# A change to a kernel

A Trainium2 kernel in Tile. Each change is traced through the code before it is run; then its result is given, and at the end why.

## The inputs

From the reference program:

~~~python
D_MODEL = 1024
BATCH = 1
SEQ = 1024
DEPTH = 2
MEM_LEN = 256
N_MIXERS = 4
GROUP_WIDTH = D_MODEL // N_MIXERS
HEAD_DIM = 64
GROUP_HEADS = GROUP_WIDTH // HEAD_DIM
Q_BLOCK = 128
RET_CHUNK = 128
RET_THETA = 10000.0
CONV_WIDTH = 4
LRU_C = 8.0
RWKV_W_RANK = 64
RWKV_A_RANK = 64
RWKV_V_RANK = 32
RWKV_G_RANK = 128
RWKV_GN_EPS = 64e-5
XATTN_HEADS = 4
XATTN_HEAD_DIM = D_MODEL // XATTN_HEADS
D_FF = 4 * D_MODEL
NORM_EPS = 1e-6
FOX_WIDTH = 3 * GROUP_WIDTH + GROUP_HEADS
LRU_WIDTH = 2 * GROUP_WIDTH
RWKV_WIDTH = 3 * GROUP_WIDTH + RWKV_W_RANK + RWKV_A_RANK + RWKV_G_RANK
RET_WIDTH = 4 * GROUP_WIDTH
FOX_OFF = 0
LRU_OFF = FOX_OFF + FOX_WIDTH
RWKV_OFF = LRU_OFF + LRU_WIDTH
RET_OFF = RWKV_OFF + RWKV_WIDTH
IN_WIDTH = RET_OFF + RET_WIDTH
kernel_name = 'hybrid_parallel_heads_decoder'
F32 = jnp.float32
~~~

The reference program's inputs, by name, type and shape:

~~~text
x: float32 [1, 1024, 1024]
mem: float32 [1, 256, 1024]
norm_mix_pre: float32 [2, 1024]
norm_mix_post: float32 [2, 1024]
norm_xa_pre: float32 [2, 1024]
norm_xa_post: float32 [2, 1024]
norm_mem: float32 [2, 1024]
norm_mlp_pre: float32 [2, 1024]
norm_mlp_post: float32 [2, 1024]
w_in: float32 [2, 1024, 3332]
w_out: float32 [2, 1024, 1024]
fox_f_bias: float32 [2, 4]
lru_conv_w: float32 [2, 4, 256]
lru_conv_b: float32 [2, 256]
lru_ra_w: float32 [2, 4, 64, 64]
lru_ra_b: float32 [2, 256]
lru_ri_w: float32 [2, 4, 64, 64]
lru_ri_b: float32 [2, 256]
lru_lambda: float32 [2, 256]
rwkv_mu: float32 [2, 1024]
rwkv_w0: float32 [2, 256]
rwkv_w2: float32 [2, 64, 256]
rwkv_a0: float32 [2, 256]
rwkv_a2: float32 [2, 64, 256]
rwkv_g2: float32 [2, 128, 256]
rwkv_k_k: float32 [2, 256]
rwkv_k_a: float32 [2, 256]
rwkv_r_k: float32 [2, 4, 64]
rwkv_gn_w: float32 [2, 256]
rwkv_gn_b: float32 [2, 256]
rwkv_v0: float32 [1, 256]
rwkv_v1: float32 [1, 256, 32]
rwkv_v2: float32 [1, 32, 256]
ret_gn_w: float32 [2, 256]
xa_wq: float32 [2, 1024, 1024]
xa_wk: float32 [2, 1024, 1024]
xa_wv: float32 [2, 1024, 1024]
xa_wo: float32 [2, 1024, 1024]
mlp_w1: float32 [2, 1024, 4096]
mlp_w2: float32 [2, 4096, 1024]
~~~

## The kernel

This version passes the check below. Parts that the changes do not touch are left out, as marked.

~~~python
from contextlib import ExitStack
import concourse.bass as bass
import concourse.tile as tile
from concourse import mybir
F32 = mybir.dt.float32
F32R = mybir.dt.float32r
BF16 = mybir.dt.bfloat16
AF = mybir.ActivationFunctionType
ALU = mybir.AluOpType
AX = mybir.AxisListType
PSUM = bass.MemoryType.PSUM
DRAM = bass.MemoryType.DRAM
D = 1024
S = 1024
MEM = 256
L = 2
G = 256
FF = 4096
EPS = 1e-6
GN_EPS = 64e-5
NT = S // 128
PP = {}
XN = 2
LAG = 2
N0, N1, LRU_N, RET0 = 3, 3, 3, 20
def _pp_layout():
    off = 0
    for name, n in (
        ("mu", 8), ("w0", 2), ("a0", 2), ("k_k", 2), ("k_a", 2), ("r_k", 2), ("v0", 2),
        ("conv_w", 8), ("conv_b", 2), ("ra_b", 2), ("ri_b", 2), ("lam", 2), ("ret_w", 2),
        ("gn_w", 4), ("gn_b", 4), ("f_b", 4),
    ):
        PP[name] = (off, n)
        off += n
    return off
NPP = _pp_layout()
def seq(*gens):
    for g in gens:
        yield from g
def alternate(*gens):
    gens = list(gens)
    while gens:
        gens = [g for g in gens if next(g, gens) is not gens]
        yield
class Kern:
    def __init__(self, ctx, tc, I, out):
        self.tc = tc
        self.nc = tc.nc
        self.I = I
        self.out = out
        pool = lambda name, **kw: ctx.enter_context(tc.tile_pool(name=name, **kw))
        self.cst = pool("cst", bufs=1)
        self.sm = pool("sm", bufs=2)
        self.big = pool("big", bufs=1)
        self.ps = pool("ps", bufs=1, space=PSUM)
        self.dr = pool("dr", bufs=1, space=DRAM)
        self.n = 0
        self.regctx = None
        self.nb = {"h": 16, "r": 16, "wr": 2, "wh": 5, "wl": 5, "x": 2, "xs": 2, "g": 2}
        self.npb = {"d": 2, "u": 4, "r": 2}
    def nm(self, s):
        self.n += 1
        return f"{s}_{self.n}"
    def open_region(self, name):
        if self.regctx is not None:
            self.regctx.close()
        self.regctx = ExitStack()
        self.reg = self.regctx.enter_context(self.tc.tile_pool(name=self.nm("reg" + name), bufs=1, reuse_waits="tile"))
    def slot(self, tag, shape=(128, 1024), dtype=F32, name="t"):
        return (self.reg if tag == "r" else self.big).tile(list(shape), dtype, name=self.nm(name), tag=tag, bufs=self.nb[tag])
    def psum(self, tag, shape=(128, 512), name="p"):
        full = self.ps.tile([128, 512], F32, name=self.nm(name), tag="ps_" + tag, bufs=self.npb[tag])
        n = 1
        for s in shape[1:]:
            n *= s
        ap = full[0:shape[0], 0:n]
        if len(shape) == 3:
            ap = ap.rearrange("p (a b) -> p a b", a=shape[1])
        elif len(shape) == 4:
            ap = ap.rearrange("p (a b c) -> p a b c", a=shape[1], b=shape[2])
        return ap
    def small(self, shape, tag, bufs=2):
        return self.sm.tile(list(shape), F32, name=self.nm(tag), tag=tag, bufs=bufs)
    def dram(self, shape, name):
        return self.dr.tile(list(shape), F32, name=self.nm(name), tag=self.nm("d" + name))
    def dma(self, out, in_):
        return self.nc.sync.dma_start(out, in_)
    def consts(self):
        nc = self.nc
        self.ident = self.cst.tile([128, 128], F32, name="ident")
        self.dma(self.ident, self.I["ident"])
        self.identb = self.cst.tile([128, 128], BF16, name="identb")
        nc.vector.tensor_copy(self.identb, self.ident)
        cm = self.slot("xs", (128, 128), name="cm")
        self.dma(cm, self.I["cmask"])
        self.cmaskb = self.cst.tile([128, 128], BF16, name="cmaskb")
        nc.vector.tensor_copy(self.cmaskb, cm)
        self.neghalf = self.cst.tile([128, 16], F32, name="neghalf")
        nc.vector.memset(self.neghalf, -0.5)
        self.pp = self.cst.tile([128, L, NPP], F32, name="pp")
        self.dma(self.pp, self.I["pp"].rearrange("l p n -> p l n"))
        self.pd = self.cst.tile([128, L, 24], F32, name="pd")
        pp, pd = self.pp, self.pd
        def col(name):
            o, n = PP[name]
            return pp[:, :, o:o + n]
        for i, name in enumerate(("w0", "a0", "v0", "ra_b", "ri_b", "ret_w")):
            nc.vector.tensor_scalar(pd[:, :, 2 * i:2 * i + 2], col(name), 0.5, None, ALU.mult)
        nc.vector.tensor_scalar(pd[:, :, 12:14], col("k_a"), -1.0, 1.0, ALU.mult, ALU.add)
        nc.vector.tensor_scalar(pd[:, :, 16:24], col("mu"), -1.0, 1.0, ALU.mult, ALU.add)
        lam = col("lam")
        t = self.small([128, L, 2], "lam0", 1)
        nc.scalar.activation(t, lam, AF.Abs)
        nc.scalar.activation(t, t, AF.Exp, scale=-1.0)
        nc.scalar.activation(t, t, AF.Ln, bias=1.0)
        m = self.small([128, L, 2], "lam1", 1)
        nc.vector.tensor_scalar(m, lam, 0.0, None, ALU.min)
        nc.vector.tensor_tensor(m, m, t, ALU.subtract)
        nc.vector.tensor_scalar(pd[:, :, 14:16], m, -2.0, None, ALU.mult)
    def par(self, l, name, i, rows=slice(0, 128)):
        o, n = PP[name]
        return self.pp[rows, l, o + i:o + i + 1]
    def half(self, l, name, i):
        o = 2 * ("w0", "a0", "v0", "ra_b", "ri_b", "ret_w").index(name)
        return self.pd[:, l, o + i:o + i + 1]
    def split(self, h, lo, src):
        self.nc.scalar.copy(h, src)
        self.nc.vector.tensor_tensor(lo, src, h, ALU.subtract)
    def wunit(self, src, n=1024, tags=("wh", "wl")):
        raw = self.slot("wr", name="wraw")
        self.dma(raw[:, 0:n], src)
        h = self.slot(tags[0], dtype=F32R, name="wh")
        lo = self.slot(tags[1], dtype=F32R, name="wl")
        self.split(h[:, 0:n], lo[:, 0:n], raw[:, 0:n])
        return h, lo
    def mm3(self, ps, wh, wl, xh, xl, first, last):
        mm = self.nc.tensor.matmul
        mm(ps, wh, xl, start=first, stop=False)
        mm(ps, wh, xh, start=False, stop=False)
        mm(ps, wl, xh, start=False, stop=last)
    def dense_fm_y(self, units, hT, evac, ahead=3):
        units = list(units)
        ws = [self.wunit(u) for _, u in units[0:ahead]]
        for i, (m, _) in enumerate(units):
            if i + ahead < len(units):
                ws.append(self.wunit(units[i + ahead][1]))
            wh, wl = (w.rearrange("p (k c) -> p k c", k=8) for w in ws[i])
            for half in (0, 1):
                ps = self.psum("d")
                for k in range(8):
                    xh, xl = hT[half][k // 2]
                    self.mm3(ps, wh[:, k], wl[:, k], xh[:, k % 2], xl[:, k % 2], k == 0, k == 7)
                    if k < 7:
                        yield
                evac(m, half, ps)
                yield
    def mm3m(self, ps, xh, xl, wh, wl, first, last):
        mm = self.nc.tensor.matmul
        mm(ps, xl, wh, start=first, stop=False)
        mm(ps, xh, wh, start=False, stop=False)
        mm(ps, xh, wl, start=False, stop=last)
    def dense_fm(self, units, hT, evac, group=4, halves=(0, 1), ws=None):
        units = list(units)
        for g0 in range(0, len(units), group):
            if ws is None or g0:
                ws = [self.wunit(u) for _, u in units[g0:g0 + group]]
            for half in halves:
                for j, (m, _) in enumerate(units[g0:g0 + group]):
                    wh, wl = (w.rearrange("p (k c) -> p k c", k=8) for w in ws[j])
                    ps = self.psum("d")
                    for k in range(8):
                        xh, xl = hT[half][k // 2]
                        self.mm3(ps, wh[:, k], wl[:, k], xh[:, k % 2], xl[:, k % 2], k == 0, k == 7)
                    evac(m, half, ps)
        return ws
    def rstd(self, ss, n, eps, k=1, ph=""):
        nc = self.nc
        t = self.small([128, max(k, 1)], "rs0" + ph, 3)
        nc.gpsimd.tensor_scalar(t[:, 0:k], ss, 1.0 / n, eps, ALU.mult, ALU.add)
        r = self.small([128, max(k, 1)], "rs1" + ph, 3)
        nc.gpsimd.tensor_tensor(r[:, 0:k], t[:, 0:k], self.neghalf[:, 0:k], ALU.pow)
        return r[:, 0:k]
    def gain(self, l, i):
        g = self.slot("g", name="gain")
        self.dma(g, self.I["gains"][l, i:i + 1, :].partition_broadcast(128))
        return g
    def new_hT(self, tag):
        r = []
        for half in range(2):
            r.append([
                tuple(self.slot(tag, (128, 2, 512), F32R, name="hT") for _ in range(2))
                for _ in range(4)
            ])
        return r
    def hT_half(self, tag):
        return [
            tuple(self.slot(tag, (128, 2, 512), F32R, name="hT") for _ in range(2))
            for _ in range(4)
        ]
    def scaled(self, x, g):
        nc = self.nc
        xs = self.slot("xs", name="xsn")
        ss = self.small([128, 1], "ssn", 3)
        nc.scalar.activation(xs, x, AF.Square, accum_out=ss)
        r = self.rstd(ss, D, EPS)
        nc.vector.scalar_tensor_tensor(xs, x, r, g, ALU.mult, ALU.mult)
        return xs
    def turn(self, xs, dst, c0, pst="u"):
        nc = self.nc
        for b in range(2):
            pt = self.psum(pst, (128, 4, 128), "pt")
            for j in range(4):
                k = 4 * b + j
                nc.tensor.transpose(pt[:, j, :], xs[:, k * 128:(k + 1) * 128], self.ident)
            for j in range(2):
                h, lo = dst(2 * b + j)
                self.split(h[:, :, c0:c0 + 128], lo[:, :, c0:c0 + 128], pt[:, 2 * j:2 * j + 2, :])
    def pre_norm(self, x, g, dst, c0):
        self.turn(self.scaled(x, g), dst, c0)
    def post_norm(self, ya, yb, x, g, pst="u"):
        nc = self.nc
        V = nc.vector
        ss = self.small([128, 2], "ssp", 3)
        jk = self.psum(pst, name="junk")
        nc.scalar.activation(jk, ya, AF.Square, accum_out=ss[:, 0:1])
        nc.scalar.activation(jk, yb, AF.Square, accum_out=ss[:, 1:2])
        s1 = self.small([128, 1], "ssq", 3)
        nc.gpsimd.tensor_tensor(s1, ss[:, 0:1], ss[:, 1:2], ALU.add)
        r = self.rstd(s1, D, EPS)
        for y, sl in ((ya, slice(0, 512)), (yb, slice(512, 1024))):
            V.tensor_tensor(y, y, g[:, sl], ALU.mult)
            V.scalar_tensor_tensor(x[:, sl], y, r, x[:, sl], ALU.mult, ALU.add)
    def turn_late(self, late, dst, tag, pst="u"):
        xs, tt = late.pop(0)
        half, c0 = tt // 4, (tt % 4) * 128
        if tt % 4 == 0:
            dst[half] = self.hT_half(tag)
        self.turn(xs, lambda kp: dst[half][kp], c0, pst)
    def load_x(self, xd, tt):
        x = self.slot("x", name="x")
        self.dma(x, xd[tt])
        return x
    def out_proj(self, w, src, gpost, gpre, xin, xout, tw, tag):
        ws = [[], []]
        def weights(n):
            for kp in range(4):
                u = self.wunit(w[n, kp], tags=("wh", "wl") if n == 0 else (tw, tw))
                ws[n].append(tuple(t.rearrange("p (k c) -> p k c", k=2) for t in u))
        weights(0)
        gp = gn = None
        dst, late = [None, None], []
        for half in range(2):
            ops, y0 = [], []
            for n in range(2):
                for j in range(4):
                    tt = 4 * half + j
                    if n == 0:
                        raw = self.slot("wr", (128, 8, 128), name="mraw")
                        for i in range(4):
                            self.dma(raw[:, 2 * i:2 * i + 2],
                                     src[i][:, :, 128 * tt:128 * tt + 128].rearrange("a p t -> p a t"))
                        mh, ml = (self.slot(tw, (128, 8, 128), F32R, name="mt") for _ in range(2))
                        self.split(mh, ml, raw)
                        ops.append((mh, ml))
                    elif ws[1] == []:
                        weights(1)
                        gp = self.gain(*gpost)
                        gn = self.gain(*gpre)
                    mh, ml = ops[j]
                    ps = self.psum("d" if n else "u")
                    for k in range(8):
                        wh, wl = ws[n][k // 2]
                        self.mm3m(ps, mh[:, k], ml[:, k], wh[:, k % 2], wl[:, k % 2], k == 0, k == 7)
                    if n == 0:
                        y0.append(ps)
                    else:
                        x = self.load_x(xin, tt)
                        self.post_norm(y0[j], ps, x, gp, "r")
                        self.dma(xout[tt], x)
                        late.append((self.scaled(x, gn), tt))
                    if len(late) > 2 or late and n == 0:
                        self.turn_late(late, dst, tag, "r")
        while late:
            self.turn_late(late, dst, tag, "r")
        return dst
    def first_norm(self):
        gn = self.gain(0, 0)
        xin = self.xd[0]
        dst = [None, None]
        for tt in range(NT):
            half, c0 = tt // 4, (tt % 4) * 128
            if tt % 4 == 0:
                dst[half] = self.hT_half("h")
            x = self.load_x(xin, tt)
            self.pre_norm(x, gn, lambda kp: dst[half][kp], c0)
        return dst
    def spill(self, dst, half, ps, st, scale=1.0):
        nc = self.nc
        if half == 0:
            st[0] = self.slot("xs", name="spl")
        nc.scalar.activation(st[0][:, 512 * half:512 * half + 512], ps, AF.Copy, scale=scale)
        if half == 1:
            self.dma(dst, st[0])
    def w_in_fm(self, l, units, hT, dsts, scale=1.0):
        nc = self.nc
        W = self.I["w_fm"]
        def evac(m, half, ps):
            st = self.slot("xs", (128, 512), name="spl")
            nc.scalar.activation(st, ps, AF.Copy, scale=scale)
            self.dma(dsts[m][:, 512 * half:512 * half + 512], st)
        yield from self.dense_fm_y([(i, W[l, m]) for i, m in enumerate(units)], hT, evac)
    def w_in_tm(self, hT, w, dst):
        nc = self.nc
        ws = [self.wunit(w[kp]) for kp in range(4)]
        ws = [tuple(t.rearrange("p (k c) -> p k c", k=2) for t in u) for u in ws]
        for tt in range(NT):
            half, c0 = tt // 4, (tt % 4) * 128
            ps = self.psum("d")
            for k in range(8):
                xh, xl = hT[half][k // 2]
                wh, wl = ws[k // 2]
                self.mm3m(ps, xh[:, k % 2, c0:c0 + 128], xl[:, k % 2, c0:c0 + 128], wh[:, k % 2], wl[:, k % 2],
                          k == 0, k == 7)
                if k < 7:
                    yield
            st = self.slot("xs", (128, 512), name="spt")
            nc.scalar.copy(st, ps)
            self.dma(dst[tt], st)
            yield
    def w_in_vf(self, l, hT, dst):
        nc = self.nc
        W = self.I["w_vf"]
# ... lines 333 to 337 left out
        for tt in range(NT):
            half, c0 = tt // 4, (tt % 4) * 128
            ps = self.psum("d", (128, 260))
            for k in range(8):
                xh, xl = hT[half][k // 2]
                wh, wl = ws[k]
                self.mm3m(ps, xh[:, k % 2, c0:c0 + 128], xl[:, k % 2, c0:c0 + 128], wh, wl, k == 0, k == 7)
                if k % 2:
                    yield
            st = self.slot("xs", (128, 260), name="spt")
            nc.scalar.copy(st, ps)
            self.dma(dst[tt], st)
            yield
    def q(self, shape=(128, 2, 256), name="rq", dtype=F32):
        return self.reg.tile(list(shape), dtype, name=self.nm(name), tag="q", bufs=32)
    def rwkv_setup(self, l, proj, vout, vfirst, mixd):
        st = dict(l=l, proj=proj, vout=vout, vfirst=vfirst, mixd=mixd)
        halo = self.small([128, 8, 1], f"halo{l}", 1)
        self.nc.vector.memset(halo, 0.0)
        M = self.small([128, 2, 64], "M", 2)
# ... lines 358 to 372 left out
    def rwkv_prep(self, st, qr, o):
        nc = self.nc
        V, A, P, T = nc.vector, nc.scalar, nc.gpsimd, nc.tensor
# ... lines 376 to 380 left out
        R = self.q
        BON = st["bon"]
# ... lines 383 to 415 left out
        A.activation(c2(cum), c2(cum), AF.Exp, scale=-1.0)
# ... lines 417 to 465 left out
        AR = [R((128, 4, 2, 64), name="AR") for _ in range(2)]
        BK = [R((128, 4, 2, 64), name="BK") for _ in range(2)]
# ... lines 468 to 500 left out
        X = [R((128, 4, 128), name="X") for _ in range(2)]
# ... lines 502 to 540 left out
    def rwkv_solve(self, st, o):
        nc = self.nc
        V, A, P, T = nc.vector, nc.scalar, nc.gpsimd, nc.tensor
        R = self.q
        Aa, td, qr = o["Aa"], o["td"], o["qr"]
        B = R((32, 2, 16, 16), name="Tb")
# ... lines 547 to 549 left out
        W = [R((128, 2, 2, 2, 64), name="W") for _ in range(2)]
# ... lines 551 to 608 left out
        flat = lambda ap: ap.rearrange("p a b -> p (a b)")
# ... lines 610 to 649 left out
    def rwkv_chain(self, st, o):
        nc = self.nc
        V, A, P, T = nc.vector, nc.scalar, nc.gpsimd, nc.tensor
        AR, Ar, X, Rs, W, AkV, pend = (o[n] for n in ("AR", "Ar", "X", "Rs", "W", "AkV", "pend"))
        M = st["M"]
        heads = [(ct, h, slice(64 * h, 64 * h + 64)) for ct in range(2) for h in range(2)]
        for c in range(4):
# ... lines 657 to 660 left out
            MP = self.small([128, 2, 64], "MP", 1)
            P.tensor_tensor(MP, M, pend[:, :, c:c + 1].to_broadcast([128, 2, 64]), ALU.mult)
            Z = self.small([128, 2, 64], "Z", 2)
# ... lines 664 to 682 left out
            M = st["M"] = Mn
            yield
    def rwkv_out(self, st, o):
        nc = self.nc
        V, A, P, T = nc.vector, nc.scalar, nc.gpsimd, nc.tensor
        l, qr = st["l"], o["qr"]
        c2 = lambda ap: ap.rearrange("p a b -> p (a b)")
        Y = o["AkV"]
# ... lines 691 to 716 left out
    def lru(self, l, proj, mixd):
        nc = self.nc
        V, A, P, T = nc.vector, nc.scalar, nc.gpsimd, nc.tensor
# ... lines 720 to 774 left out
    def ret(self, l, tmq, tmv, mixd):
        nc = self.nc
        V, A, P, T = nc.vector, nc.scalar, nc.gpsimd, nc.tensor
        H = lambda shape=(128, 512), name="re": self.q(shape, name)
# ... lines 779 to 877 left out
    def fox_gates(self, l, vfd):
        nc = self.nc
        V, A, P, T = nc.vector, nc.scalar, nc.gpsimd, nc.tensor
# ... lines 881 to 883 left out
        o, _ = PP["f_b"]
# ... lines 885 to 887 left out
        A.activation(e, e, AF.Exp, scale=-1.0)
        A.activation(e, e, AF.Ln, bias=1.0)
# ... lines 890 to 907 left out
    def fox(self, l, qkd, vfd, cd, mixd):
        nc = self.nc
        V, A, P, T = nc.vector, nc.scalar, nc.gpsimd, nc.tensor
        n = [0]
        def H(shape=(128, 1024), dtype=F32, name="fo"):
            n[0] += 1
            return self.slot("xgxg"[n[0] - 16] if 16 <= n[0] < 20 else "h", shape, dtype, name=name)
# ... lines 915 to 946 left out
        def row_max(h, b):
# ... lines 948 to 967 left out
            for j in range(4):
                T.transpose(pm[:, 128 * j:128 * j + 128], mc[:, j:j + 1], self.ident)
            bs = slice(512 * b, 512 * b + 512)
            A.copy(q2[96:97, bs], pm)
            V.tensor_tensor(q2[64:65, bs], pm, q2[96:97, bs], ALU.subtract)
            yield
        def values(ct, b):
            ot = self.q((128, 4, 2, 64), name="fot")
            for hh in range(2):
                h = 2 * ct + hh
                q1, q2, k1, k2 = qk[h]
                pT = []
                for kt in range(4 * b + 4):
                    pT.append(self.q((128, 512), name="fpt"))
                    q0 = max(0, 128 * kt - 512 * b)
                    ps = self.psum("u", (128, 512))
                    diag = kt >= 4 * b
                    ks, qs = slice(128 * kt, 128 * kt + 128), slice(512 * b + q0, 512 * b + 512)
                    T.matmul(ps[:, q0:512], k1[:, ks], q1[:, qs], start=True, stop=False)
                    T.matmul(ps[:, q0:512], k2[0:97, ks], q2[0:97, qs], start=False, stop=not diag)
                    if diag:
                        T.matmul(ps[:, q0:q0 + 128], self.cmaskb, self.identb, start=False, stop=True)
                    A.activation(pT[-1][:, q0:512], ps[:, q0:512], AF.Exp)
                    yield
                po = self.psum("u", (128, 4, 65))
                for j in range(4):
                    last = 4 * b + j
                    for kt in range(last + 1):
                        if kt % 4 == 3:
                            yield
                        T.matmul(po[:, j], pT[kt][:, 128 * j:128 * j + 128], vt[kt // 3][:, kt % 3, h],
                                 start=kt == 0, stop=kt == last)
                ri = self.small([128, 4, 1], "fri", 2)
                V.reciprocal(ri, po[:, :, 64:65])
                V.tensor_tensor(ot[:, :, hh], po[:, :, 0:64], ri.to_broadcast([128, 4, 64]), ALU.mult)
            py = self.psum("u", (128, 4, 128))
            for j in range(4):
                T.transpose(py[:, j], ot[:, j].rearrange("p a b -> p (a b)"), self.ident)
            ost = self.q((128, 512), name="fost")
            A.copy(ost, py.rearrange("p a b -> p (a b)"))
            self.dma(mixd[0][ct][:, 512 * b:512 * b + 512], ost)
        qk = [None] * 4
        for h in (0, 1):
            yield from load(h)
        yield "kv"
        for h in (2, 3):
            yield from load(h)
        rm = [[row_max(h, b) for b in range(2)] for h in range(4)]
        yield from seq(*rm[0], *rm[1])
        yield from alternate(seq(values(0, 0), values(0, 1)), seq(*rm[2], *rm[3]))
        yield from seq(values(1, 0), values(1, 1))
    def mem_kv(self, l, kd, vd):
        nc = self.nc
        V, A, P, T = nc.vector, nc.scalar, nc.gpsimd, nc.tensor
        gm = self.slot("xs", name="gain")
        self.dma(gm, self.I["gains"][l, 6:7, :].partition_broadcast(128))
        mT = [tuple(self.slot(tag, (128, 4, 256), F32R, name="mT") for tag in "xg") for _ in range(2)]
        for mt in range(2):
            x = self.slot("wr", name="mem")
            self.dma(x, self.I["mem"][128 * mt:128 * mt + 128])
            self.pre_norm(x, gm, lambda kp: tuple(t[:, 2 * (kp % 2):2 * (kp % 2) + 2, :] for t in mT[kp // 2]),
                          128 * mt)
        yield
        ws = [self.wunit(self.I["xa_wk"][l, m]) for m in range(3)]
        for m in range(8):
            if m + 3 < 8:
                ws.append(self.wunit(self.I["xa_wk"][l, m + 3]))
            wh, wl = (w.rearrange("p (k c) -> p k c", k=8) for w in ws[m])
            ps = self.psum("d", (128, 256))
            for k in range(8):
                xh, xl = mT[k // 4]
                self.mm3(ps, wh[:, k], wl[:, k], xh[:, k % 4], xl[:, k % 4], k == 0, k == 7)
                if k % 2:
                    yield
            st = self.slot("xs", (128, 256), name="kst")
            A.copy(st, ps)
            self.dma(kd[m // 4][:, m % 4], st)
        for n in range(2):
            ws = [self.wunit(self.I["xa_wv"][l, n, kp]) for kp in range(4)]
            ws = [tuple(t.rearrange("p (k c) -> p k c", k=2) for t in u) for u in ws]
            for mt in range(2):
                ps = self.psum("d")
                for k in range(8):
                    xh, xl = mT[k // 4]
                    wh, wl = ws[k // 2]
                    sl = slice(128 * mt, 128 * mt + 128)
                    self.mm3m(ps, xh[:, k % 4, sl], xl[:, k % 4, sl], wh[:, k % 2], wl[:, k % 2], k == 0, k == 7)
                    yield
                st = self.slot("xs", (128, 512), name="vst")
                A.copy(st, ps)
                self.dma(vd[mt][:, 512 * n:512 * n + 512], st)
    def xattn(self, l, hT, kv, od):
        nc = self.nc
        V, A, P, T = nc.vector, nc.scalar, nc.gpsimd, nc.tensor
        q = [None] * 4
        def evac(m, half, ps):
            h = m // 2
            if q[h] is None:
                q[h] = [[self.slot("h", (128, 2, 512), F32R, name="xq") for _ in range(2)] for _ in range(2)]
            qh, ql = (t[:, m % 2] for t in q[h][half])
            A.activation(qh, ps, AF.Copy, scale=1.0 / 16)
            V.scalar_tensor_tensor(ql, ps, 1.0 / 16, qh, ALU.mult, ALU.subtract)
        def memory(h):
            raw = self.slot("wr", (128, 2, 2, 256), name="kvraw")
            self.dma(raw[:, 0], kv[0][h // 2][:, 2 * (h % 2):2 * (h % 2) + 2])
            for mt in range(2):
                self.dma(raw[:, 1, mt], kv[1][mt][:, 256 * h:256 * h + 256])
            m = [self.slot("h", (128, 2, 2, 256), F32R, name="kvm") for _ in range(2)]
            self.split(m[0], m[1], raw)
            return m
        def attend(h, half, m):
            mh, ml = m
            qh, ql = q[h][half]
            ph, pl = (self.slot("h", (128, 2, 512), F32R, name="xpT") for _ in range(2))
            for tp in range(2):
                ps = self.psum("u", (128, 2, 256))
                for j in range(2):
                    sl = slice(128 * (2 * tp + j), 128 * (2 * tp + j) + 128)
                    for i in range(2):
                        self.mm3m(ps[:, j], qh[:, i, sl], ql[:, i, sl], mh[:, 0, i], ml[:, 0, i], i == 0, i == 1)
                mx = self.small([128, 2], "xmx", 3)
                V.tensor_reduce(mx, ps, AX.X, ALU.max, negate=True)
                p = self.slot("g", (128, 2, 256), name="xp")
                sm = self.small([128, 2], "xsm", 3)
                for j in range(2):
                    A.activation(p[:, j], ps[:, j], AF.Exp, bias=mx[:, j:j + 1], accum_out=sm[:, j:j + 1])
                ri = self.small([128, 2], "xri", 3)
                V.reciprocal(ri, sm)
                for j in range(2):
                    P.tensor_scalar(p[:, j], p[:, j], ri[:, j:j + 1], None, ALU.mult)
                yield
                pt = self.psum("u", (128, 2, 2, 128))
                for j in range(2):
                    for mt in range(2):
                        T.transpose(pt[:, mt, j], p[:, j, 128 * mt:128 * mt + 128], self.ident)
                sl = slice(256 * tp, 256 * tp + 256)
                flat = pt.rearrange("p m j t -> p m (j t)")
                self.split(ph[:, :, sl], pl[:, :, sl], flat)
                yield
            for j in range(2):
                ps = self.psum("r")
                for mt in range(2):
                    c = slice(128 * j, 128 * j + 128)
                    self.mm3(ps, mh[:, 1, mt, c], ml[:, 1, mt, c], ph[:, mt], pl[:, mt], mt == 0, mt == 1)
                st = self.slot("xs", (128, 512), name="xo")
                A.copy(st, ps)
                self.dma(od[h][j][:, 512 * half:512 * half + 512], st)
                yield
        units = [(m, self.I["xa_wq"][l, m]) for m in range(8)]
        wq = self.dense_fm_y(units, hT, evac)
        for _ in range(32):
            next(wq)
        for h in range(4):
            m = memory(h)
            for i, _ in enumerate(seq(attend(h, 0, m), attend(h, 1, m))):
                for _ in range(XN):
                    next(wq, None)
            if h < 3:
                for _ in range(32 - 12 * XN):
                    next(wq)
    def mlp(self, l, hT, gpost, gpre, xin, xout, last):
        nc = self.nc
        V, A, P, T = nc.vector, nc.scalar, nc.gpsimd, nc.tensor
        acc = [self.slot("r", name="acc") for _ in range(NT)]
        nblk = FF // 512
        dst, late = [None, None], []
        for b in range(nblk):
            hid = [None] * 4
            def evac(m, half, ps):
                if half == 0:
                    hid[m] = tuple(self.slot("r", dtype=F32R, name="hid") for _ in range(2))
                hh, ll = hid[m]
                sl = slice(512 * half, 512 * half + 512)
                t = self.slot("xs", (128, 2, 512), name="hr")
                A.activation(t[:, 0], ps, AF.Relu)
                V.scalar_tensor_tensor(t[:, 1], ps, 0.0, t[:, 0], ALU.max, ALU.mult)
                self.split(hh[:, sl], ll[:, sl], t[:, 1])
            self.dense_fm([(m, self.I["mlp_w1"][l, 4 * b + m]) for m in range(4)], hT, evac)
            ws = [self.wunit(self.I["mlp_w2"][l, 4 * b + m]) for m in range(4)]
            if b == nblk - 1:
                gp = self.gain(*gpost)
                gn = None if last else self.gain(*gpre)
            for tt in range(NT):
                half, c0 = tt // 4, (tt % 4) * 128
                for n in range(2):
                    ps = self.psum("d")
                    cs = slice(512 * n, 512 * n + 512)
                    for m in range(4):
                        hh, ll = hid[m]
                        wh, wl = ws[m]
                        sl = slice(128 * tt, 128 * tt + 128)
                        self.mm3m(ps, hh[:, sl], ll[:, sl], wh[:, cs], wl[:, cs], m == 0, m == 3)
                    if b == 0:
                        A.copy(acc[tt][:, cs], ps)
                    else:
                        V.tensor_tensor(acc[tt][:, cs], ps, acc[tt][:, cs], ALU.add)
                if b == nblk - 1:
                    x = self.load_x(xin, tt)
                    self.post_norm(acc[tt][:, 0:512], acc[tt][:, 512:1024], x, gp)
                    self.dma(xout[tt], x)
                    if not last:
                        late.append((self.scaled(x, gn), tt))
                        if tt >= LAG:
                            self.turn_late(late, dst, "h")
        while late:
            self.turn_late(late, dst, "h")
        return dst
    def run(self, nl=L, upto=99):
        I = self.I
# ... lines 1177 to 1180 left out
        self.open_region("k")
        hT = self.first_norm()
        vfirst = None
        for l in range(nl):
            hT = self.layer(l, hT, vfirst)
            vfirst = self.vout
        self.regctx.close()
    def layer(self, l, hT, vfirst):
        I = self.I
        last = l == L - 1
        pj = [self.dram([128, S], "pj") for _ in range(16)]
        mixd = [self.dram([2, 128, S], "mx") for _ in range(4)]
        tq = [self.dram([128, 512], "tq") for _ in range(NT)]
        tv = [self.dram([128, 512], "tv") for _ in range(NT)]
# ... lines 1195 to 1197 left out
        self.open_region("m")
        def weave(chains, fill, n):
            chains = [c for c in chains]
            while chains:
                chains = [c for c in chains if next(c, self) is not self]
                for _ in range(n):
                    next(fill, None)
        def dense():
            yield from self.w_in_fm(l, range(12, 16), hT, pj[12:16])
            lru = self.lru(l, pj[12:16], mixd)
            for g in (self.w_in_fm(l, range(8, 10), hT, pj[8:10], 0.125), self.w_in_fm(l, range(10, 12), hT, pj[10:12]),
                      self.w_in_vf(l, hT, vf)):
                for i, _ in enumerate(g):
                    if i % LRU_N == 0:
                        next(lru, None)
                    yield
            for _ in lru:
                yield
            cd = self.fox_gates(l, vf)
            mem = self.mem_kv(l, *kv)
            next(mem)
            yield
            yield from self.w_in_tm(hT, I["w_ret"][l, 1], tv)
            for i, _ in enumerate(self.w_in_tm(hT, I["w_ret"][l, 0], tq)):
                tm[0] = i
                yield
            for x in self.fox(l, pj[8:12], vf, cd, mixd):
                yield
                if x == "kv":
                    yield from mem
        def ret():
            while tm[0] < RET0:
                yield
            yield from self.ret(l, tq, tv, mixd)
        tm = [0]
        kv = [self.dram([128, 4, 256], "kd") for _ in range(2)], [self.dram([128, D], "vd") for _ in range(2)]
        order = (6, 7, 2, 3, 0, 1, 4, 5)
        first = self.w_in_fm(l, order, hT, [pj[m] for m in order])
        for i in range(16 * 5):
            next(first)
        st = self.rwkv_setup(l, pj, vout, vfirst, mixd)
        fill = seq(first, dense())
        oq = [{} for _ in range(4)]
        weave([seq(self.rwkv_prep(st, 0, oq[0]), self.rwkv_solve(st, oq[0]))], fill, N0)
        for i in range(4):
            ch = [seq(self.rwkv_chain(st, oq[i]), self.rwkv_out(st, oq[i]))]
            if i < 3:
                ch.append(seq(self.rwkv_prep(st, i + 1, oq[i + 1]), self.rwkv_solve(st, oq[i + 1])))
            else:
                ch.append(ret())
            weave(ch, fill, N1)
        for _ in fill:
            pass
        self.open_region("a")
        x = self.xd[3 * l:3 * l + 4]
        od = [self.dram([2, 128, S], "xo") for _ in range(4)]
        hT = self.out_proj(I["w_out"][l], mixd, (l, 1), (l, 2), x[0], x[1], "h", "r")
        self.xattn(l, hT, kv, od)
        hT = self.out_proj(I["xa_wo"][l], od, (l, 3), (l, 4), x[1], x[2], "r", "h")
        return self.mlp(l, hT, (l, 5), None if last else (l + 1, 0), x[2], x[3], last)
def _host(inp):
    import numpy as np
    f = np.float32
    g = {k: np.asarray(v) for k, v in inp.items()}
    A = {}
    A["x"] = np.ascontiguousarray(g["x"][0])
    A["mem"] = np.ascontiguousarray(g["mem"][0])
    A["gains"] = np.stack([g["norm_mix_pre"], g["norm_mix_post"], g["norm_xa_pre"], g["norm_xa_post"],
                           g["norm_mlp_pre"], g["norm_mlp_post"], g["norm_mem"]], axis=1)
    def stat(w):
        l, k, n = w.shape
        return np.ascontiguousarray(
            w.reshape(l, k // 128, 128, n // 128, 128).transpose(0, 3, 2, 1, 4)).reshape(l, n // 128, 128, k)
    def mov(w):
        l, k, n = w.shape
        return np.ascontiguousarray(
            w.reshape(l, k // 256, 2, 128, n // 512, 512).transpose(0, 4, 1, 3, 2, 5)
        ).reshape(l, n // 512, k // 256, 128, 1024)
    w = g["w_in"]
    F, LR, RW, RE = 0, 772, 1284, 2308
# ... lines 1278 to 1280 left out
    A["w_ret"] = mov(w[:, :, RE:RE + 1024])
    A["w_out"] = mov(g["w_out"])
    A["xa_wo"] = mov(g["xa_wo"])
    A["xa_wv"] = mov(g["xa_wv"])
    A["xa_wk"] = stat(g["xa_wk"])
# ... lines 1286 to 1295 left out
    lw = np.zeros((L, 128, 2, 2, 64), f)
    for i, nme in enumerate(("lru_ra_w", "lru_ri_w")):
        for h in range(4):
            ct, o = h // 2, 64 * (h % 2)
# ... lines 1300 to 1302 left out
    def put(name, v, l0=0):
        o, n = PP[name]
        v = np.asarray(v)
        pp[l0:, :, o:o + n] = v.reshape(v.shape[0], n, 128).transpose(0, 2, 1)
# ... lines 1307 to 1322 left out
    A["pp"] = pp
    A["ident"] = np.eye(128, dtype=f)
    i = np.arange(128)
    A["cmask"] = np.where(i[None, :] <= i[:, None], f(0), f(-1e30)).astype(f)
# ... lines 1327 to 1336 left out
    half = 32
# ... lines 1338 to 1349 left out
        ps = slice(64 * (h % 2), 64 * (h % 2) + 64)
# ... lines 1351 to 1355 left out
def kernel(**inputs):
    import numpy as np
    import concourse.bacc as bacc
    from concourse.bass_utils import run_bass_kernel_spmd
    arrays = _host(inputs)
    nc = bacc.Bacc("TRN2", target_bir_lowering=False, num_devices=1)
    aps = {k: nc.dram_tensor("in_" + k, v.shape, F32, kind="ExternalInput").ap() for k, v in arrays.items()}
    out = nc.dram_tensor("out", (S, D), F32, kind="ExternalOutput").ap()
    with tile.TileContext(nc) as tc, ExitStack() as ctx:
        Kern(ctx, tc, aps, out).run()
    r = run_bass_kernel_spmd(nc, [{"in_" + k: v for k, v in arrays.items()}], core_ids=[0])
    return np.asarray(r.results[0]["out"]).reshape(1, S, D)
~~~

## The check

Each version is built for the chip and then run in the instruction-level simulator with its race detector on. The run must end, and the outputs must be finite and agree with the reference within bounds. A version can fail by a data race, a semaphore race, a deadlock, NaN or inf, wrong values, a read of memory that it has not written, or a refusal by the build. The simulator fills memory that was never written with NaN and refuses most reads of bytes that still belong to an earlier tile. Tile gives a tile its slot at its first write; tiles of one tag take their slots in the order in which the code first writes them, while other ready work may be reordered; a deadlock over slots is found when the kernel is built. The race detector takes semaphore waits and drains, with what follows from them, as order. Queue order serves between TensorE's matmuls and transposes, except in the row-tile case below; on another engine it does not order a compute instruction's write after an earlier compute instruction's read, whatever the distance. It also counts as data races, when nothing orders them, two engines on one PSUM bank and 32-partition quadrant, reads included; two matmuls from different row tiles of one tiling mode into one bank and quadrant; and two Pool instructions in which different Q7 cores both read or both write the same 16 partitions, the cores being counted from each operand's start partition. A wait on an engine's compute instruction covers its earlier compute instructions. Most reads of SBUF or PSUM bytes last written under another tensor's name are refused, padding included.

## Change 1, to the kernel above

~~~diff
--- before.py
+++ after.py
@@ -20,7 +20,6 @@
 GN_EPS = 64e-5
 NT = S // 128
 PP = {}
-XN = 2
 LAG = 2
 N0, N1, LRU_N, RET0 = 3, 3, 3, 20
 def _pp_layout():
@@ -138,22 +137,22 @@
         mm(ps, wh, xl, start=first, stop=False)
         mm(ps, wh, xh, start=False, stop=False)
         mm(ps, wl, xh, start=False, stop=last)
-    def dense_fm_y(self, units, hT, evac, ahead=3):
+    def dense_fm_y(self, units, hT, evac, ahead=3, paired=0):
         units = list(units)
+        n = len(units) - paired
         ws = [self.wunit(u) for _, u in units[0:ahead]]
-        for i, (m, _) in enumerate(units):
-            if i + ahead < len(units):
+        for i, half in [(i, h) for i in range(n) for h in (0, 1)] + [(i, h) for h in (0, 1) for i in range(n, n + paired)]:
+            if half == 0 and i + ahead < len(units):
                 ws.append(self.wunit(units[i + ahead][1]))
             wh, wl = (w.rearrange("p (k c) -> p k c", k=8) for w in ws[i])
-            for half in (0, 1):
-                ps = self.psum("d")
-                for k in range(8):
-                    xh, xl = hT[half][k // 2]
-                    self.mm3(ps, wh[:, k], wl[:, k], xh[:, k % 2], xl[:, k % 2], k == 0, k == 7)
-                    if k < 7:
-                        yield
-                evac(m, half, ps)
-                yield
+            ps = self.psum("d")
+            for k in range(8):
+                xh, xl = hT[half][k // 2]
+                self.mm3(ps, wh[:, k], wl[:, k], xh[:, k % 2], xl[:, k % 2], k == 0, k == 7)
+                if k < 7:
+                    yield
+            evac(units[i][0], half, ps)
+            yield
     def mm3m(self, ps, xh, xl, wh, wl, first, last):
         mm = self.nc.tensor.matmul
         mm(ps, xl, wh, start=first, stop=False)
@@ -240,7 +239,7 @@
         x = self.slot("x", name="x")
         self.dma(x, xd[tt])
         return x
-    def out_proj(self, w, src, gpost, gpre, xin, xout, tw, tag):
+    def out_proj(self, w, src, gpost, gpre, xin, xout, tw, tag, dst):
         ws = [[], []]
         def weights(n):
             for kp in range(4):
@@ -248,7 +247,7 @@
                 ws[n].append(tuple(t.rearrange("p (k c) -> p k c", k=2) for t in u))
         weights(0)
         gp = gn = None
-        dst, late = [None, None], []
+        late = []
         for half in range(2):
             ops, y0 = [], []
             for n in range(2):
@@ -271,6 +270,8 @@
                     for k in range(8):
                         wh, wl = ws[n][k // 2]
                         self.mm3m(ps, mh[:, k], ml[:, k], wh[:, k % 2], wl[:, k % 2], k == 0, k == 7)
+                        if k < 7:
+                            yield
                     if n == 0:
                         y0.append(ps)
                     else:
@@ -280,9 +281,9 @@
                         late.append((self.scaled(x, gn), tt))
                     if len(late) > 2 or late and n == 0:
                         self.turn_late(late, dst, tag, "r")
+                    yield
         while late:
             self.turn_late(late, dst, tag, "r")
-        return dst
     def first_norm(self):
         gn = self.gain(0, 0)
         xin = self.xd[0]
@@ -1056,7 +1057,7 @@
                 st = self.slot("xs", (128, 512), name="vst")
                 A.copy(st, ps)
                 self.dma(vd[mt][:, 512 * n:512 * n + 512], st)
-    def xattn(self, l, hT, kv, od):
+    def xattn(self, l, hT, kv, od, after):
         nc = self.nc
         V, A, P, T = nc.vector, nc.scalar, nc.gpsimd, nc.tensor
         q = [None] * 4
@@ -1075,56 +1076,70 @@
             m = [self.slot("h", (128, 2, 2, 256), F32R, name="kvm") for _ in range(2)]
             self.split(m[0], m[1], raw)
             return m
-        def attend(h, half, m):
-            mh, ml = m
+        def scores(h, half, tp, m):
             qh, ql = q[h][half]
-            ph, pl = (self.slot("h", (128, 2, 512), F32R, name="xpT") for _ in range(2))
-            for tp in range(2):
-                ps = self.psum("u", (128, 2, 256))
-                for j in range(2):
-                    sl = slice(128 * (2 * tp + j), 128 * (2 * tp + j) + 128)
-                    for i in range(2):
-                        self.mm3m(ps[:, j], qh[:, i, sl], ql[:, i, sl], mh[:, 0, i], ml[:, 0, i], i == 0, i == 1)
-                mx = self.small([128, 2], "xmx", 3)
-                V.tensor_reduce(mx, ps, AX.X, ALU.max, negate=True)
-                p = self.slot("g", (128, 2, 256), name="xp")
-                sm = self.small([128, 2], "xsm", 3)
-                for j in range(2):
-                    A.activation(p[:, j], ps[:, j], AF.Exp, bias=mx[:, j:j + 1], accum_out=sm[:, j:j + 1])
-                ri = self.small([128, 2], "xri", 3)
-                V.reciprocal(ri, sm)
-                for j in range(2):
-                    P.tensor_scalar(p[:, j], p[:, j], ri[:, j:j + 1], None, ALU.mult)
-                yield
-                pt = self.psum("u", (128, 2, 2, 128))
-                for j in range(2):
-                    for mt in range(2):
-                        T.transpose(pt[:, mt, j], p[:, j, 128 * mt:128 * mt + 128], self.ident)
-                sl = slice(256 * tp, 256 * tp + 256)
-                flat = pt.rearrange("p m j t -> p m (j t)")
-                self.split(ph[:, :, sl], pl[:, :, sl], flat)
-                yield
+            ps = self.psum("u", (128, 2, 256))
+            for j in range(2):
+                sl = slice(128 * (2 * tp + j), 128 * (2 * tp + j) + 128)
+                for i in range(2):
+                    self.mm3m(ps[:, j], qh[:, i, sl], ql[:, i, sl], m[0][:, 0, i], m[1][:, 0, i], i == 0, i == 1)
+            mx = self.small([128, 2], "xmx", 3)
+            V.tensor_reduce(mx, ps, AX.X, ALU.max, negate=True)
+            p = self.slot("g", (128, 2, 256), name="xp")
+            sm = self.small([128, 2], "xsm", 3)
+            for j in range(2):
+                A.activation(p[:, j], ps[:, j], AF.Exp, bias=mx[:, j:j + 1], accum_out=sm[:, j:j + 1])
+            ri = self.small([128, 2], "xri", 3)
+            V.reciprocal(ri, sm)
+            for j in range(2):
+                P.tensor_scalar(p[:, j], p[:, j], ri[:, j:j + 1], None, ALU.mult)
+            return p
+        def turn(tp, p, ph, pl):
+            pt = self.psum("u", (128, 2, 2, 128))
+            for j in range(2):
+                for mt in range(2):
+                    T.transpose(pt[:, mt, j], p[:, j, 128 * mt:128 * mt + 128], self.ident)
+            sl = slice(256 * tp, 256 * tp + 256)
+            self.split(ph[:, :, sl], pl[:, :, sl], pt.rearrange("p m j t -> p m (j t)"))
+        def values(h, half, m, ph, pl):
             for j in range(2):
                 ps = self.psum("r")
+                c = slice(128 * j, 128 * j + 128)
                 for mt in range(2):
-                    c = slice(128 * j, 128 * j + 128)
-                    self.mm3(ps, mh[:, 1, mt, c], ml[:, 1, mt, c], ph[:, mt], pl[:, mt], mt == 0, mt == 1)
+                    self.mm3(ps, m[0][:, 1, mt, c], m[1][:, 1, mt, c], ph[:, mt], pl[:, mt], mt == 0, mt == 1)
                 st = self.slot("xs", (128, 512), name="xo")
                 A.copy(st, ps)
                 self.dma(od[h][j][:, 512 * half:512 * half + 512], st)
-                yield
         units = [(m, self.I["xa_wq"][l, m]) for m in range(8)]
-        wq = self.dense_fm_y(units, hT, evac)
+        fill = self.dense_fm_y(units, hT, evac, paired=2)
         for _ in range(32):
-            next(wq)
-        for h in range(4):
-            m = memory(h)
-            for i, _ in enumerate(seq(attend(h, 0, m), attend(h, 1, m))):
-                for _ in range(XN):
-                    next(wq, None)
-            if h < 3:
-                for _ in range(32 - 12 * XN):
-                    next(wq)
+            next(fill)
+        m = [memory(0)] + [None] * 3
+        steps = [(h, half, tp) for h in range(4) for half in range(2) for tp in range(2)]
+        p, pT = {}, {}
+        for k in range(len(steps) + 2):
+            n = 8 if k < 8 or k >= 12 else 4
+            if k < len(steps):
+                h, half, tp = steps[k]
+                p[k] = scores(h, half, tp, m[h])
+                if k % 4 == 1 and h < 3:
+                    m[h + 1] = memory(h + 1)
+            for _ in range(n // 2):
+                next(fill, None)
+            if 1 <= k <= len(steps):
+                h, half, tp = steps[k - 1]
+                if tp == 0:
+                    pT[h, half] = [self.slot("h", (128, 2, 512), F32R, name="xpT") for _ in range(2)]
+                turn(tp, p.pop(k - 1), *pT[h, half])
+            if k >= 2 and steps[k - 2][2] == 1:
+                h, half, tp = steps[k - 2]
+                values(h, half, m[h], *pT.pop((h, half)))
+            if k == 15:
+                for _ in fill:
+                    pass
+                fill = after
+            for _ in range(n - n // 2):
+                next(fill, None)
     def mlp(self, l, hT, gpost, gpre, xin, xout, last):
         nc = self.nc
         V, A, P, T = nc.vector, nc.scalar, nc.gpsimd, nc.tensor
@@ -1251,9 +1266,15 @@
         self.open_region("a")
         x = self.xd[3 * l:3 * l + 4]
         od = [self.dram([2, 128, S], "xo") for _ in range(4)]
-        hT = self.out_proj(I["w_out"][l], mixd, (l, 1), (l, 2), x[0], x[1], "h", "r")
-        self.xattn(l, hT, kv, od)
-        hT = self.out_proj(I["xa_wo"][l], od, (l, 3), (l, 4), x[1], x[2], "r", "h")
+        hT = [None, None]
+        for _ in self.out_proj(I["w_out"][l], mixd, (l, 1), (l, 2), x[0], x[1], "h", "r", hT):
+            pass
+        hO = [None, None]
+        after = self.out_proj(I["xa_wo"][l], od, (l, 3), (l, 4), x[1], x[2], "r", "h", hO)
+        self.xattn(l, hT, kv, od, after)
+        for _ in after:
+            pass
+        hT = hO
         return self.mlp(l, hT, (l, 5), None if last else (l + 1, 0), x[2], x[3], last)
 def _host(inp):
     import numpy as np
~~~

### Trace

**Step 1, the diff in order.**
- Constants: `XN` goes; its only printed uses were in `xattn`.
- `dense_fm_y`: one flat list of (unit, half) pairs. `paired` makes the last units run half-major. Tags wr, wh, wl, PSUM d.
- `out_proj`: becomes a generator, `dst` is passed in, yields are added. Tags wh, wl, wr, h/r, xs, g, x, PSUM u, d, r.
- `xattn`: `attend` splits into `scores`, `turn`, `values`, run as an 18-trip pipeline. Tags h, g, xs, wr, small tiles, PSUM u and r. `fill` changes to `after` at k == 15.
- `layer`: drains the first `out_proj`, hands the second to `xattn`, then drains it. DRAM `od`, lists `hT` and `hO`.

**Step 2, dense_fm_y with default `paired=0`.** n = len(units), so the pairs are (0,0),(0,1),(1,0)... The append is guarded by `half == 0`, hence once per unit and before its matmuls, as before. `evac(units[i][0], half, ps)` passes the same m. Each pair gives 7 yields plus one after evac, so 8. The `16 * 5` prefetch in `layer` still means five units.

**Step 3, dense_fm_y with `paired=2` and 8 units.** n = 6. Pairs run (0,0)..(5,1), then (6,0),(7,0),(6,1),(7,1). Weights 0..2 come first; i = 0..4 append 3..7. At i=4, units 4 to 7 are live, which is 4 of 5 in wh and wl. At the tail only 6 and 7 are live. In `evac`, m=6 half 0 makes the q[3] list; m=7 and both half-1 visits find it. All columns `m % 2` of both halves get written.

**Step 4, are the queries written before `scores` reads them?** The prologue's 32 nexts finish units 0 and 1, both halves: q[0]. From k=0 to 7 each trip takes 8.
- End of k=3: 32 more, so units 2, 3 are done. k=4 is the first h=1 step.
- End of k=7: 64, so units 4, 5 are done. k=8 is the first h=2 step.
- k=8..11 take 4 each: 80. The 16 are (6,0),(7,0), exactly q[3][0], read at k=12 and 13.
- k=12, 13 take 8 each: 96, giving (6,1),(7,1). k=14 reads q[3][1].

The counts land exactly, with no slack but no shortfall. Nexts at k=14 meet an exhausted generator, covered by `next(fill, None)`.

**Step 5, the pipeline indices.** `memory(h + 1)` runs at k = 1, 5, 9, and first reads are at k = 4, 8, 12. `turn` runs for k=1..16 on step k-1. pT is created at tp 0 and reused at tp 1. `values` runs at odd k = 3..17 on step k-2, whose tp is 1 and whose second `turn` was at k-1. Thus k=3 uses pT[0,0], columns 0:256 written at k=1 and 256:512 at k=2. At k=17, step 15 gives values(3,1). All eight (h, half) pairs are stored to `od`.

**Step 6, does tag h (16 slots) jam?** Live tiles in code order:
- q0 4, kvm0 2 → 6. k=0: q1 half 0 → 8. k=1: kvm1 10, pT00 12, q1 half 1 14.
- k=3: its scores are the last read of q0's half 1, so q0 is gone; pT01 enters, so at most 16 even if nothing is credited. values(0,0) then frees pT00.
- k=4: q2 half 0; live are kvm0 2, q1 4, kvm1 2, pT01 2, q2 2 = 12.
- k=5: kvm2 14; q1 half 0 finished with scores; pT10 enters → 14. values(0,1) frees four → 10; q2 half 1 → 12.
- k=7: q1 half 1 is freed and pT11 enters; values(1,0) frees pT10 → 10.
- k=9: q2 half 0 out, kvm3 in, pT20 in → 12; values(1,1) frees 4 → 8; q3 half 0 → 10.
- k=13: after values(2,1), 6 remain, being q3 half 1, kvm3, pT30.
- k=15: pT31 in, q3 half 1 out; values(3,0) leaves kvm3 and pT31, 4.

The second `out_proj` later takes 8 per half for dst, when the attention tiles are finished. Leftovers of the first `out_proj` have only their own splits and matmuls as readers, and the loop `for _ in self.out_proj(...)` emits those before `xattn`. No cycle.

**Step 7, tag g with 2 slots.** p now outlives its step: at trip k, p[k-1] is live when p[k] is written, and p[k-2] was turned at k-1. Two live, two slots. Could gains intrude? `gp` and `gn` come only when n == 1, after 4 × 8 = 32 nexts of `after`. `xattn` gives it 4 + 8 + 8 = 20. The gains are written after p15's `turn`, so the tag is free.

**Step 8, PSUM u with 4 banks.** `after` holds y0 tiles in u. In code order: scores(15), pt for step 14, y0[0] (nexts 1 to 8, ending in the first half of k=16), pt for step 15, y0[1], then y0[2]. The last pt needs p15 and pT31, neither waiting for y0. It is released by `split`, leaving four banks for y0[0..3]. No later u tile appears before n=1 releases y0: `post_norm` and `turn_late` use "r", n=1 matmuls use "d", and `values` at k=17 uses "r". Interleaved groups sit in separate tiles. The Trainium skill's PSUM page makes `first_mm` clear only its own bank and the quadrants written, so an open y0 sum survives another group's start.

**Step 9, does `after` read `od` too early?** This is the riskiest move. `src[i][:, :, 128 * tt:128 * tt + 128]` takes all four heads for tt. At k=15, `values` for step 13 = (3,0) is coded before `fill = after`, and the four nexts follow. So columns 0:512 of every `od[h]` have a preceding writer. Half 1 of head 3 is stored at k=17, when 16 nexts have been taken: only tt 0 and 1 are read. The last four reach tt=2. tt=4 comes after 64 nexts, in the drain. The read follows the write under one DRAM tile, so the dependency is tracked and waits on the store's completion.

**Step 10, tags r, wh, wr, xs.** `after` writes its first mt tiles in r at k=15; the 16 `hT` tiles had their last reader at next 96, k=13. `weights(0)` takes 4 of 5 wh/wl slots, with units 6 and 7 already consumed in code. Every wr tile of `out_proj` and `xattn` is released by its own split. In xs, `values` uses each tile briefly, and the late queue starts only at n=1, beyond the interleave. Its third pending tile needs the first one's transposes, which do not depend on it.

**Step 11, Python and the handover.** `turn_late` fills `dst[half]` in the passed list, so `hT` is complete after the first drain and `hO` after the second. `xattn`'s local `turn` does not shadow `self.turn`. Inner `m` and `p` are locals of the helpers. Region "a" is still open when `after` runs lazily. Operands, shapes and engines of each instruction are those of the removed body; GpSimd still touches only SBUF. Parts of `layer` are left out; the printed part shows every changed call.

**Step 12, weighing.** No fault was found. The closest margins are the q[3] timing, the two g slots and the early `od` read. The last is closed by `values(h, half, m[h], ...)` standing before `fill = after` at k=15. The forecast is that the version passes.

Verdict before the run: it passes the check (chance of passing: 92 in 100).

### Result

The version passed the check.

## Why change 1 passed

A near version produced NaN or inf:

~~~text
NonfiniteError: xo_1332_6479 has 32768 nan elements, 100%
~~~

From that version to this one:

~~~diff
--- before.py
+++ after.py
@@ -1119,8 +1119,4 @@
         p, pT = {}, {}
         for k in range(len(steps) + 2):
-            if k == 15:
-                for _ in fill:
-                    pass
-                fill = after
             n = 8 if k < 8 or k >= 12 else 4
             if k < len(steps):
@@ -1139,4 +1135,8 @@
                 h, half, tp = steps[k - 2]
                 values(h, half, m[h], *pT.pop((h, half)))
+            if k == 15:
+                for _ in fill:
+                    pass
+                fill = after
             for _ in range(n - n // 2):
                 next(fill, None)
~~~

The place most easily broken is the hand-over to `after`, which reads `od` while `xattn` is still filling it. Its first `next` runs `weights(0)` and then loads `src[i][:, :, 128 * tt:128 * tt + 128]` of all four heads for tt 0. Head 3's first half is stored only by `values(h, half, m[h], ...)` for step 13, at k = 15.

In this version `fill = after` stands below that call, so the first four nexts of `after` follow it. The near version switches at the top of the trip. The `n // 2` = 4 nexts before `values` then load head 3's columns 0:128 with no earlier writer in code. Tile draws a dependency only from accesses already traced, so nothing makes that load wait.

The message names an `xo` tensor with 32768 elements, all NaN. One such load covers 2 × 128 × 128 = 32768, which matches the whole slice. The message does not name the instruction; the load of tt 0 from `od[3]` is the likely one.

The second half holds too. `values` for step 15 stores it at k = 17, after 4 + 8 + 4 = 16 nexts, when only tt 0 and 1 have been loaded. tt 4 comes after 64 nexts. The deciding rule, a writer before the reader in code order, follows from the code and the checker's NaN fill.

On a chip. No chip run of this version is shown, and a pass in the simulator leaves that open.

The trace in hindsight. The forecast was right. Step 9 decided it: it found that `values` for step 13 stands before `fill = after`, the very order that the near version reverses.



Recounted: the query filler takes 32 + 64 + 16 + 16 = 128 nexts, equal to 16 pairs of 8, so it is exhausted by the end of k = 13. `after` gets 4 + 8 + 8 = 20 nexts inside `xattn`, below the 32 that precede the gains. Tag h peaks at 14 by the trace's releases, within 16 slots.

The pass settles the doubts on the exact q[3] timing, the two g slots and the four u banks in the checker.

To carry over. When a consumer generator is interleaved with the producer of its DRAM input, count the nexts up to its first load of each slice and check that every writer of that slice, the last head's included, stands earlier in code.
